# A change to a kernel

A Trainium2 kernel in raw Bass. Each change is traced through the code before it is run; then its result is given, and at the end why.

## The inputs

From the reference program:

~~~python
D_MODEL = 1024
BATCH = 1
SEQ = 2048
DEPTH = 1
D_MIX = D_MODEL
D_CONV = D_MIX // 2
D_REC = D_MIX - D_CONV
CONV_WIDTH = 31
REC_EXPAND = 128
REC_HEADS = D_REC // REC_EXPAND
REC_DK = REC_EXPAND
REC_DV = D_REC // REC_HEADS
CHUNK = 64
D_IN = 2 * D_CONV + 4 * D_REC
IN_SPLITS = (D_CONV, 2 * D_CONV, 2 * D_CONV + D_REC, 2 * D_CONV + 2 * D_REC, 2 * D_CONV + 3 * D_REC)
N_GROUPS = 4
EXPERTS_PER_GROUP = 8
N_EXPERTS = N_GROUPS * EXPERTS_PER_GROUP
TOP_K = 2
D_EXPERT = D_MODEL // 4
EXPERT_BLOCK = 128
EPS = 1e-6
kernel_name = "hybrid_conv_hgrn2_hmoe_adaln"
_drawn_inputs = setup_inputs
def setup_inputs(seed: int = 0) -> dict:
    key = jax.random.key(seed)
    ks = jax.random.split(key, 24)
    nrm = jax.random.normal
    f32 = jnp.float32
    L, D = DEPTH, D_MODEL
    return {
        "x": nrm(ks[0], (BATCH, SEQ, D), f32),
        "c": nrm(ks[1], (BATCH, D), f32),
        "w_ada": nrm(ks[2], (L, D, 6 * D), f32) * (0.5 * D ** -0.5),
        "b_ada": nrm(ks[3], (L, 6 * D), f32) * 0.01,
        "g_pre_mix": 1.0 + 0.01 * nrm(ks[4], (L, D), f32),
        "g_post_mix": 1.0 + 0.01 * nrm(ks[5], (L, D), f32),
        "w_in": nrm(ks[6], (L, D, D_IN), f32) * D ** -0.5,
        "dw_kernel": nrm(ks[7], (L, CONV_WIDTH, D_CONV), f32) * CONV_WIDTH ** -0.5,
        "dw_bias": nrm(ks[8], (L, D_CONV), f32) * 0.01,
        "conv_ln_gain": 1.0 + 0.01 * nrm(ks[9], (L, D_CONV), f32),
        "conv_ln_bias": nrm(ks[10], (L, D_CONV), f32) * 0.01,
        "lb_logits": nrm(ks[11], (L + 1, D_REC), f32) * 0.1,
        "rec_norm_gain": 1.0 + 0.01 * nrm(ks[12], (L, REC_DV), f32),
        "w_out": nrm(ks[13], (L, D_MIX, D), f32) * D_MIX ** -0.5,
        "g_pre_ffn": 1.0 + 0.01 * nrm(ks[14], (L, D), f32),
        "g_post_ffn": 1.0 + 0.01 * nrm(ks[15], (L, D), f32),
        "w_router_group": nrm(ks[16], (L, D, N_GROUPS), f32) * D ** -0.5,
        "b_router_group": nrm(ks[17], (L, N_GROUPS), f32) * 0.01,
        "w_router_expert": nrm(ks[18], (L, D, N_EXPERTS), f32) * D ** -0.5,
        "b_router_expert": nrm(ks[19], (L, N_EXPERTS), f32) * 0.01,
        "w_gate": nrm(ks[20], (L, N_EXPERTS, D, D_EXPERT), f32) * D ** -0.5,
        "w_up": nrm(ks[21], (L, N_EXPERTS, D, D_EXPERT), f32) * D ** -0.5,
        "w_down": nrm(ks[22], (L, N_EXPERTS, D_EXPERT, D), f32) * D_EXPERT ** -0.5,
    }
def setup_inputs(seed=0):
    import zlib
    import numpy as np
    out = dict(_drawn_inputs(seed))
    spreads = {}
    factors = {'g_post_mix': 3.306,
     'dw_bias': 2.996,
     'conv_ln_gain': 3.862,
     'conv_ln_bias': 3.623,
     'lb_logits': 3.434,
     'rec_norm_gain': 3.389,
     'g_post_ffn': 8.0,
     'b_router_expert': 2.958}
    for name, (base, spread) in spreads.items():
        noise = np.random.default_rng([zlib.crc32(name.encode()), seed]).standard_normal(out[name].shape)
        drawn = base * np.exp(spread * noise) if base else spread * noise
        out[name] = __import__('jax').numpy.asarray(drawn.astype(out[name].dtype))
    for name, factor in factors.items():
        out[name] = (out[name] * factor).astype(out[name].dtype)
    return out
~~~

## The kernel

This version passes the check below. Parts that the changes do not touch are left out, as marked.

~~~python
import concourse.bass as bass
from concourse import mybir
from contextlib import ExitStack
F32 = mybir.dt.float32
F32R = mybir.dt.float32r
I32 = mybir.dt.int32
U32 = mybir.dt.uint32
BF16 = mybir.dt.bfloat16
ALU = mybir.AluOpType
ACT = mybir.ActivationFunctionType
AX = mybir.AxisListType
P = 128
D = 1024
KD = D // P
SEQ = 2048
DC = 512
NCH = DC // P
# ... lines 18 to 20 left out
T = 512
NB = SEQ // T
NT = T // P
# ... lines 24 to 27 left out
FE = 256
# ... lines 29 to 42 left out
def wait(eng, sem, value):
    if isinstance(value, int) and value <= 0:
        return
    eng.wait_ge(sem, value)
# ... lines 47 to 49 left out
class Chain:
# ... lines 51 to 55 left out
    def sync(self):
        wait(self.eng, self.sem, self.base + self.n)
    def link(self, ins):
        self.step(ins)
        self.sync()
def mixer_phase(nc, ap, c):
    with ExitStack() as ctx:
        sb = lambda n, s, d=F32: ctx.enter_context(nc.sbuf_tensor(n, s, d))
# ... lines 64 to 71 left out
        hT_high, hT, hT_rest = c.hT_high, c.hT, c.hT_rest
        NSLOT = 3
# ... lines 74 to 79 left out
        xt_of = lambda t, i: (xres if t == 0 and i >= 2 else xt)[:, i % 2]
# ... lines 81 to 83 left out
        sq = u_all[:, 0:NCH * T].rearrange("p (k n) -> p k n", k=NCH)
# ... lines 85 to 92 left out
        ob = sb("ob", [P, 2, DC])
# ... lines 94 to 96 left out
        sums = sb("sums", [P, 48])
# ... lines 98 to 106 left out
        vec_in, mask_step, turned, cols_ready, cond_ready = (
            sem(n) for n in ("vec_in", "mask_step", "turned", "cols_ready", "cond_ready"))
# ... lines 109 to 113 left out
        GROUP = P // 4
# ... lines 115 to 125 left out
        x_rstd, x_normed, xT_ready, hT_ready = sem("x_rstd"), sem("x_normed"), sem("xT_ready"), sem("hT_ready")
# ... lines 127 to 132 left out
        y_ready, y_rstd, x1_ready, x1_rstd, xn_ready = sem("y_ready"), sem("y_rstd"), sem("x1_ready"), sem("x1_rstd"), sem("xn_ready")
# ... lines 134 to 142 left out
        oT_psum, yT_rec, yT_conv = sem("oT_psum"), sem("yT_rec"), sem("yT_conv")
# ... lines 144 to 189 left out
        def present(kind, at, t):
            if kind in TILE_WORK:
                return at[0] >= (2 if t == 0 else 0) and (t < NB or at[0] < 2)
            if kind in NEXT_WORK:
                return t < NB - 1
            if kind in FIRST_WORK:
                return t == 0
            if kind in LAST_WORK:
                return t == NB - (kind == "late")
            return t < NB
        TILE_WORK = ("y", "r", "l", "ysum", "x1sum", "rin", "ynorm", "x1norm", "logit")
        NEXT_WORK = ("T", "piece", "xsum", "raw", "high", "split", "xnorm", "input", "rest")
        FIRST_WORK = ("ada", "columns", "rows", "bias", "mods", "gains", "row", "bcopy")
        LAST_WORK = ("late", "last", "group", "expert")
# ... lines 204 to 210 stand in the diff
            kind, i, half = unit
            if kind == "T":
                return hT_raw[half], (t + 1) * NT + i + 1
            if kind == "y":
                return y_normed, 2 * tile_no(t, i) + half + 1
            if kind == "r":
# ... lines 217 to 228 left out
        def _(sp):
            def load_x(t, i):
                wait(sp, proj_ready, t * AU)
                if t > 0 and i >= 2:
                    sp.wait_ge(xT_ready, t * 2 * NT + 2 * (i - 2) + 2)
                sp.dma_start(xt_of(t, i), x_d[t * T + i * P:t * T + (i + 1) * P, :]).then_inc(x_landed(t, i)[0], 16)
            def load_piece(t, j):
                wait(sp, proj_ready, t * AU + 2 * (j - NSLOT) + 2)
# ... lines 237 to 258 left out
            sp.wait_ge(proj_ready, NB * AU)
# ... lines 260 to 266 left out
        def _(pool):
# ... lines 268 to 329 left out
            for s in x1_stored + xn_stored:
                pool.wait_ge(s, NB * 32)
            pool.wait_ge(y_cleared, (NTILES + 1) * 16)
        @block.tensor
        def _(pe):
            taken = {4: (cols_ready, 2), 5: (cols_ready, 2)}
            def take(kind, i, half, t):
                n = bank_of((kind, i, half), t)
                if n in taken:
                    pe.wait_ge(*taken[n])
                taken[n] = reader((kind, i, half), t)
                return bank[n]
# ... lines 342 to 369 left out
            def ada_columns(m):
# ... lines 371 to 374 left out
                if m == 5:
                    pe.wait_ge(masked, NB * NT)
# ... lines 377 to 391 left out
            def piece_half(t, n):
                j, half = n // 2, n % 2
                high, rest = piece_view(win_high[:, j % NSLOT]), piece_view(win_rest[:, j % NSLOT])
# ... lines 395 to 404 left out
                else:
                    for s in range(2):
                        tok = slice((2 * half + s) * P, (2 * half + s + 1) * P)
                        to = out[:, s * 256:(s + 1) * 256]
                        for k in range(KD):
                            nc.tensor.matmul(to, hT_high[:, k, tok], high[:, k, :], start=(k == 0), stop=False)
                            nc.tensor.matmul(to, hT_high[:, k, tok], rest[:, k, :], start=False, stop=False)
                            last = nc.tensor.matmul(to, hT_rest[:, k, tok], high[:, k, :], start=False, stop=(k == KD - 1))
                last.then_inc(proj_ready, 1)
            def first_quarter(n, s):
                pe.wait_ge(rest_ready, 1)
                pe.wait_ge(hT_ready, 2 * s + 2)
                out = take("A", n, 0, 0) if s == 0 else place("A", n, 0, 0)
                high, rest = piece_view(win_high[:, 0]), piece_view(win_rest[:, 0])
                cols, tok = slice(n * P, (n + 1) * P), slice(s * 256, (s + 1) * 256)
                for k in range(KD):
                    nc.tensor.matmul(out[:, tok], high[:, k, cols], hT_high[:, k, tok], start=(k == 0), stop=False)
                    nc.tensor.matmul(out[:, tok], high[:, k, cols], hT_rest[:, k, tok], start=False, stop=False)
                    last = nc.tensor.matmul(out[:, tok], rest[:, k, cols], hT_high[:, k, tok], start=False, stop=(k == KD - 1))
                if s == 1:
                    last.then_inc(proj_ready, 1)
            def project(t):
                for n in range(2, AU):
                    piece_half(t, n)
                    if t == 0 and n == 8:
# ... lines 430 to 445 stand in the diff
                    out = take("r", i, half, t)
                    for j in range(4):
                        k = half * 4 + j
                        last = nc.tensor.transpose(out[:, j * P:(j + 1) * P], xres[:, i % 2, k * P:(k + 1) * P], c.ident[:])
                    last.then_inc(rT_ready, 1)
            def logits(t, i):
                pe.wait_ge(rin_ready, 2 * tile_no(t, i) + 2)
                out = take("l", i, 0, t)
# ... lines 454 to 456 left out
            def mean(t):
                pe.wait_ge(conv_step, (t + 1) * CONV_STEPS)
                wait(pe, masked, t * NT)
# ... lines 460 to 462 left out
            def variance(t):
                wait(pe, o_saved, t * NT)
# ... lines 465 to 468 left out
            def scores(t, i):
                tok = slice(i * P, (i + 1) * P)
                if i == 0:
# ... lines 472 to 475 left out
                    wait(pe, yT_rec, t * NT)
# ... lines 477 to 519 left out
            def turn_outputs(t, i):
# ... lines 521 to 526 left out
                for h in range(NH):
                    last = nc.tensor.transpose(out[:, h * P:(h + 1) * P], ob[:, i % 2, h * P:(h + 1) * P], c.ident[:])
                last.then_inc(oT_psum, 1)
# ... lines 530 to 541 left out
            def bias_rows():
                pe.wait_ge(*taken[3])
                pe.wait_ge(bias_ready, 1)
                nc.tensor.matmul(bank[3][:, 0:NR], c.ones[0:1, :], c.brow[0:1, :], start=True, stop=True).then_inc(row_done, 1)
                taken[3] = mod_ready, 3
            FIRST = [("mean",), ("ada", 0), ("ada", 1), ("T", 0), ("var",), ("A", 0), ("T", 1), ("B", 0), ("O", 0), ("T", 2),
                     ("A", 1), ("columns",), ("B", 1), ("T", 3), ("O", 1), ("A", 2), ("oT", 0), ("B", 2), ("rows",),
# ... lines 549 to 559 stand in the diff
                     ("B", 3), ("r", 2), ("O", 3), ("l", 2), ("r", 3), ("oT", 2), ("oT", 3), ("l", 3)]
            TAIL = [("y", 0, 0), ("y", 0, 1), ("y", 1, 0), ("y", 1, 1), ("last",), ("r", 0), ("l", 0), ("r", 1), ("l", 1)]
            def steps(t):
                for kind, *at in FIRST if t == 0 else TAIL if t == NB else FINAL if t == NB - 1 else MIDDLE:
                    if not present(kind, at, t):
                        continue
                    if kind == "T":
                        turn_in(t + 1, *at)
                    elif kind == "piece":
                        piece_half(t + 1, *at)
                    elif kind in FIRST_WORK:
                        {"ada": ada_half, "columns": middle_columns, "rows": gain_rows, "bias": bias_rows}[kind](*at)
                    elif kind in LAST_WORK:
                        ada_columns(5)
                    else:
                        {"y": y_half, "r": router_turn, "l": logits, "mean": mean, "var": variance, "A": scores, "B": state_sums,
                         "O": outputs, "oT": turn_outputs}[kind](t, *at)
            pe.wait_ge(mask_step, 2)
            pe.wait_ge(vec_in, 16 * len(EARLY_VECS))
            nc.tensor.transpose(pS[:, 0:SPLIT_VEC], tmp[0:SPLIT_VEC, 0:P], c.ident[0:SPLIT_VEC, 0:SPLIT_VEC]).then_inc(turned, 1)
# ... lines 580 to 592 left out
            last.then_inc(turned, 1)
# ... lines 594 to 603 left out
            for t in range(NB):
                project(t)
                steps(t)
            steps(NB)
        @block.scalar
        def _(act):
            A = nc.scalar.activation
# ... lines 611 to 620 stand in the diff
                act.wait_ge(xT_ready, t * 2 * NT + 2 * i + 1)
                out = place("T", i, 0, t - 1)
                for k in range(4):
                    last = A(hT[:, k, i * P:(i + 1) * P], out[:, k * P:(k + 1) * P], ACT.Identity,
                             scale=c.scale1[:, k:k + 1], bias=c.shift1[:, k:k + 1])
                last.then_inc(hT_raw[0], 1)
            def high_input(t, i):
# ... lines 628 to 630 left out
                A(hT_high[:, :, tok], hT[:, :, tok], ACT.Copy).then_inc(hT_split, 1)
            def split_piece(t, j):
# ... lines 633 to 637 left out
                elif j == 2 and t > 0:
                    for s in xn_stored:
                        act.wait_ge(s, 32 * t - 16)
                else:
                    wait(act, proj_ready, t * AU + 2 * (j - NSLOT) + 2)
                A(win_high[:, j % NSLOT], win[:, j % NSLOT], ACT.Copy).then_inc(high_ready, 1)
            def gates(t):
                for j in range(NCH):
                    act.wait_ge(proj_ready, t * AU + 2 * j + 2)
                    if j == 0:
                        wait(act, ln_normed, t * NCH)
                    A(u[:, j, HALO:], bank[(2 * j + 1) % 4][:], ACT.Sigmoid).then_inc(gate_sig, 1)
                    split_piece(t, j + 2)
                for h in range(NH):
                    n = 8 + 2 * h
                    act.wait_ge(proj_ready, t * AU + n + 1)
                    if h == 0:
                        wait(act, o_ready, t * 2 * NT)
                        wait(act, keT_psum, t * NT)
# ... lines 657 to 661 left out
                for h in range(NH):
                    n = t * NH + h
                    act.wait_ge(q_parts, 3 * n + 3)
                    A(ki[:, h], ki[:, h], ACT.Identity, scale=c.oneless[:, h:h + 1], bias=c.lb[:, h:h + 1]).then_inc(forget_ready, 1)
                    act.wait_ge(forget_ready, n + 1)
                    act.wait_ge(q_gated, n + 1)
                    A(ke[:, h], ki[:, h], ACT.Identity, scale=-1.0, bias=c.ones[:, 0:1]).then_inc(ke_ready, 1)
# ... lines 669 to 677 left out
                for j in range(2):
                    for half in range(2):
                        n = 20 + 2 * j + half
                        act.wait_ge(proj_ready, t * AU + n + 1)
                        if n == 20:
                            wait(act, o_gated, t * NT)
# ... lines 684 to 686 left out
            def save_row(rows, p, columns, parts=(0, 1)):
                act.wait_ge(*rows_done(p))
                wait(act, ada_cols_done, columns)
# ... lines 690 to 694 left out
            def head_exps(t, h):
# ... lines 696 to 699 left out
                A(scr[:, 0:T], ki[:, h], ACT.Exp).then_inc(exp_ready, 1)
                A(decay[:, h], ki[:, h, CH - 1::CH], ACT.Exp).then_inc(exp_ready, 1)
                A(scr[:, T:2 * T], ki[:, h], ACT.Exp, scale=-1.0).then_inc(exp_ready, 1)
# ... lines 703 to 705 left out
            def y_sums(t, w):
                g = tile_no(t, w)
                ch = Chain(act, a_out, 7 * g)
                if w < 2:
                    act.wait_ge(proj_ready, min(t + 1, NB) * AU)
                s = sums[:, 8 + 2 * (w % 2):10 + 2 * (w % 2)]
                r = sums[:, 12 + w % 2:13 + w % 2]
                wait(act, x1_ready, g - 1)
                wait(act, logit_ready, g - 1)
                for half in range(2):
                    act.wait_ge(y_ready, 2 * g + half + 1)
                    ch.link(A(yt[:, w % 2, half * 512:(half + 1) * 512], place("y", w, half, t)[:], ACT.Square,
                              accum_out=s[:, half:half + 1]))
                ch.link(A(r, s[:, 0:1], ACT.Identity, bias=s[:, 1:2]))
                ch.link(A(r, r, ACT.Ln, bias=c.epsc[:], scale=1.0 / D))
                A(r, r, ACT.Exp, scale=-0.5).then_inc(y_rstd, 1)
            def x1_sums(t, w):
# ... lines 723 to 730 left out
                A(r, r, ACT.Ln, bias=c.epsc[:], scale=1.0 / D).then_inc(x1_rstd, 1)
                act.wait_ge(x1_rstd, 2 * g + 1)
                A(r, r, ACT.Exp, scale=-0.5).then_inc(x1_rstd, 1)
            def router_in(t, w):
                g = tile_no(t, w)
                act.wait_ge(x1_stored[w % 2], t * 32 + 16 * (w // 2))
                for half in range(2):
                    act.wait_ge(rT_ready, 2 * g + half + 1)
                    A(yt[:, w % 2, half * 512:(half + 1) * 512], place("r", w, half, t)[:], ACT.Copy).then_inc(rin_ready, 1)
            def squares(t, k):
                act.wait_ge(centred, t * NCH + k + 1)
                A(sq[:, k, :], cv[:, k], ACT.Square).then_inc(squared, 1)
            def variance(t):
                act.wait_ge(var_ready, t + 1)
                A(sq[:, 0, :], pO[:], ACT.Ln, bias=c.epsc[:], scale=1.0 / DC).then_inc(a_ln, 1)
                act.wait_ge(a_ln, 5 * t + 1)
                A(sq[:, 0, :], sq[:, 0, :], ACT.Exp, scale=-0.5).then_inc(ln_rstd, 1)
            def conv_gate(t):
                for k in range(NCH):
                    act.wait_ge(ln_normed, t * NCH + k + 1)
                    A(cv[:, k], cv[:, k], ACT.Silu, scale=col("conv_ln_gain", k), bias=col("conv_ln_bias", k)).then_inc(ln_out, 1)
# ... lines 752 to 757 left out
            def square_outputs(t, i):
                act.wait_ge(o_saved, t * NT + i + 1)
                wait(act, o_ms, t * NT + i)
                A(tmp[:], ob[:, i % 2], ACT.Square).then_inc(o_squared, 1)
            def outputs_rstd(t, i):
                ch = Chain(act, a_ln, 5 * t + 1 + i)
                own = sums[:, 32 + 4 * i:36 + 4 * i]
                act.wait_ge(o_ms, t * NT + i + 1)
                ch.link(A(own, own, ACT.Ln, bias=c.epsc[:], scale=1.0 / P))
                A(own, own, ACT.Exp, scale=-0.5).then_inc(o_rstd, 1)
            def save_turned(t, i):
                act.wait_ge(oT_psum, t * NT + i + 1)
                wait(act, y_ready, 2 * (t * NT + i) - 2)
                A(yT[:, i % 2, NH:, :], (pT, pD)[i % 2][:].rearrange("p (h n) -> p h n", h=NH), ACT.Copy,
                  scale=col("rec_norm_gain", 0)).then_inc(yT_rec, 1)
            FIRST = [("ln", 0), ("ln", 1), ("ln", 2), ("end", 0), ("exps", 0), ("xsum", 0), ("ln", 3), ("sq", 0), ("exps", 1),
                     ("end", 1), ("xsum", 1), ("exps", 2), ("end", 2), ("sq", 1), ("raw", 0), ("row",), ("end", 3),
                     ("sq", 2), ("exps", 3), ("sq", 3), ("split", 0), ("xsum", 2), ("high", 0), ("key", 0), ("var",),
                     ("raw", 1), ("raw", 2), ("xsum", 3), ("osq", 0), ("key", 1), ("gate",), ("high", 1), ("orstd", 0),
                     ("osq", 1), ("key", 2), ("turned", 0), ("raw", 3), ("orstd", 1), ("turned", 1), ("ysum", 2),
# ... lines 778 to 791 stand in the diff
                     ("orstd", 0), ("x1sum", 1), ("key", 2), ("turned", 0), ("rin", 1), ("osq", 1), ("orstd", 1),
                     ("turned", 1), ("ysum", 2), ("x1sum", 2), ("osq", 2), ("key", 3), ("orstd", 2), ("ysum", 3),
                     ("rin", 2), ("x1sum", 3), ("osq", 3), ("orstd", 3), ("rin", 3), ("turned", 2), ("turned", 3)]
            TAIL = [("ysum", 0), ("x1sum", 0), ("ysum", 1), ("rin", 0), ("x1sum", 1), ("rin", 1)]
            def steps(t):
                for kind, *at in FIRST if t == 0 else TAIL if t == NB else FINAL if t == NB - 1 else MIDDLE:
                    if not present(kind, at, t):
                        continue
                    if kind in NEXT_WORK:
                        {"xsum": x_sums, "raw": raw_input, "high": high_input, "split": split_piece}[kind](t + 1, *at)
                    elif kind in FIRST_WORK:
                        save_row(bank[0:2], 9, 3)
                    else:
                        {"ln": log_forget, "exps": head_exps, "end": end_exp, "sq": squares, "var": variance, "gate": conv_gate,
                         "ysum": y_sums, "x1sum": x1_sums, "rin": router_in, "key": save_keys, "osq": square_outputs,
                         "orstd": outputs_rstd, "turned": save_turned}[kind](t, *at)
# ... lines 808 to 833 left out
        def _(dve):
            V = nc.vector
            def norm_in(t, i):
                dve.wait_ge(x_rstd, t * NT + i + 1)
                V.tensor_scalar(xt_of(t, i), xt_of(t, i), sums[:, i:i + 1], None, ALU.mult).then_inc(x_normed, 1)
            def ada_sums(m, halves=(0, 1)):
                if m in (2, 5):
                    dve.wait_ge(proj_ready, AU if m == 2 else NB * AU)
                for half in halves:
# ... lines 843 to 846 left out
                        if half == 0 and k == 0:
                            ins = V.tensor_scalar(ada_acc[m], w, factor, None, ALU.mult)
                        else:
                            mod_chain.sync()
                            ins = V.scalar_tensor_tensor(out=ada_acc[m], in0=w, scalar=factor, in1=ada_acc[m],
                                                         op0=ALU.mult, op1=ALU.add)
                        mod_chain.step(ins)
# ... lines 854 to 859 stand in the diff
                    k = 4 + j
                    last = V.tensor_scalar(hT[:, k, i * P:(i + 1) * P], out[:, j * P:(j + 1) * P],
                                           c.scale1[:, k:k + 1], c.shift1[:, k:k + 1], ALU.mult, ALU.add)
                last.then_inc(hT_raw[1], 1)
            def rest_of_input(t, i):
                dve.wait_ge(hT_split, t * NT + i + 1)
                tok = slice(i * P, (i + 1) * P)
                V.tensor_tensor(hT_rest[:, :, tok], hT[:, :, tok], hT_high[:, :, tok].bitcast(F32),
# ... lines 868 to 871 left out
            def conv(t):
# ... lines 873 to 877 left out
                def taps(pair, w0, w1):
                    for w in range(w0, w1):
                        for j in pair:
                            if w == 0:
                                dve.wait_ge(u_ready, t * NCH + j + 1)
                                wait(dve, yT_conv, t * NT)
# ... lines 884 to 892 left out
                wait(dve, ln_normed, t * NCH)
# ... lines 894 to 932 left out
            def scan(t, h):
                dve.wait_ge(logf_ready, t * NH + h + 1)
                V.tensor_tensor_scan(ki[:, h], c.restart[:], ki[:, h], 0.0, ALU.mult, ALU.add).then_inc(b_ready, 1)
            def to_end(t, h):
# ... lines 937 to 941 left out
                V.tensor_tensor(tmp[:].rearrange("p (n k) -> p n k", k=CH),
                                b3[:, :, CH - 1:CH].to_broadcast([P, T // CH, CH]), b3, ALU.subtract).then_inc(diff_ready, 1)
            def decayed(t, h):
# ... lines 945 to 947 left out
                V.tensor_tensor(qd[:, h], qd[:, h], scr[:, 0:T], ALU.mult).then_inc(exp_used, 1)
                dve.wait_ge(exp_ready, 3 * n + 3)
                dve.wait_ge(diff_ready, n + 1)
                V.tensor_tensor(ki[:, h], ke[:, h], scr[:, T:2 * T], ALU.mult).then_inc(exp_used, 1)
# ... lines 952 to 954 left out
            def y_norm(t, w):
                g = tile_no(t, w)
                dve.wait_ge(y_rstd, g + 1)
                wait(dve, x1_stored[w % 2], 16 * (2 * t - 1 + w // 2))
# ... lines 959 to 966 left out
            def x1_norm(t, w):
                dve.wait_ge(x1_rstd, 2 * tile_no(t, w) + 2)
                V.tensor_scalar(xres[:, w % 2], yt[:, w % 2], sums[:, 14 + w % 2:15 + w % 2], None, ALU.mult).then_inc(xn_ready, 1)
            def save_logits(t, w):
                g = tile_no(t, w)
                dve.wait_ge(logit_ready, g + 1)
                V.tensor_tensor(c.logits[:, g, :],
                                place("l", w, 0, t)[:, 0:NR], c.brow[:], ALU.add).then_inc(logit_saved, 1)
            def centre(t):
# ... lines 976 to 979 left out
            def scale_conv(t):
                dve.wait_ge(ln_rstd, t + 1)
                for k in range(NCH):
                    V.tensor_tensor(cv[:, k], cv[:, k], sq[:, 0, :], ALU.mult).then_inc(ln_normed, 1)
            def place_conv(t, i):
                wait(dve, y_ready, 2 * (t * NT + i) - 2)
# ... lines 986 to 988 left out
            def mask(t, i):
# ... lines 990 to 993 left out
            def next_state(t, i, s):
                m = 2 * i + s
                dve.wait_ge(dstate_ready, t * 2 * NT + 2 * i + 2)
                wait(dve, state_ready, t * 2 * NT + m)
                if s == 1:
                    dve.wait_ge(o_ready, 2 * (t * NT + i + 1))
                for h in range(NH):
                    hc = slice(h * P, (h + 1) * P)
                    last = V.scalar_tensor_tensor(out=c.state[:, 1 - s, hc], in0=c.state[:, s, hc],
                                                  scalar=decay[:, h, m:m + 1], in1=(pD, pT)[s][:, hc], op0=ALU.mult, op1=ALU.add)
                last.then_inc(state_ready, 1)
            def save_outputs(t, i):
# ... lines 1006 to 1015 stand in the diff
                V.tensor_reduce(sums[:, 32 + 4 * i:36 + 4 * i], tmp[:].rearrange("p (h n) -> p h n", h=NH), axis=AX.X, op=ALU.add).then_inc(o_ms, 1)
            def gate_outputs(t, i):
                dve.wait_ge(o_rstd, t * NT + i + 1)
                dve.wait_ge(g_parts, (t + 1) * 4)
                for h in range(NH):
                    hc = slice(h * P, (h + 1) * P)
                    last = V.scalar_tensor_tensor(out=ob[:, i % 2, hc], in0=ob[:, i % 2, hc], scalar=sums[:, 32 + 4 * i + h:33 + 4 * i + h],
                                                  in1=gs[:, i, hc], op0=ALU.mult, op1=ALU.mult)
                last.then_inc(o_gated, 1)
            FIRST = [("scan", 0), ("scan", 1), ("diff", 0), ("centre",), ("head", 0), ("diff", 1), ("xnorm", 0), ("scan", 2),
                     ("head", 1), ("diff", 2), ("scan", 3), ("xnorm", 1), ("head", 2), ("diff", 3), ("ada", 0),
                     ("raw", 0), ("head", 3), ("ada", 1), ("state", 0, 0), ("mask", 0), ("raw", 1), ("xnorm", 2),
                     ("state", 0, 1), ("scale",), ("osave", 0), ("mask", 1), ("raw", 2), ("xnorm", 3), ("oms", 0),
                     ("state", 1, 0), ("mods",), ("state", 1, 1), ("osave", 1), ("gateo", 0), ("raw", 3), ("oms", 1),
                     ("mask", 2), ("state", 2, 0), ("gateo", 1), ("place", 0), ("gains",), ("rest", 0), ("input", 0),
                     ("input", 1), ("osave", 2), ("place", 1), ("state", 2, 1), ("input", 2), ("ynorm", 2),
# ... lines 1032 to 1048 stand in the diff
                     ("ynorm", 1), ("mask", 1), ("osave", 0), ("state", 1, 0), ("oms", 0), ("gateo", 0),
                     ("state", 1, 1), ("logit", 0), ("osave", 1), ("x1norm", 1), ("mask", 2), ("state", 2, 0),
                     ("place", 1), ("oms", 1), ("gateo", 1), ("logit", 1), ("state", 2, 1), ("ynorm", 2), ("osave", 2),
                     ("x1norm", 2), ("mask", 3), ("oms", 2), ("gateo", 2), ("place", 2), ("state", 3, 0), ("ynorm", 3),
                     ("osave", 3), ("logit", 2), ("x1norm", 3), ("oms", 3), ("state", 3, 1), ("gateo", 3),
                     ("logit", 3), ("place", 3), ("late", 1)]
            TAIL = [("group",), ("ynorm", 0), ("x1norm", 0), ("expert",), ("ynorm", 1), ("x1norm", 1), ("last",), ("logit", 0), ("logit", 1)]
            def steps(t):
                for kind, *at in FIRST if t == 0 else TAIL if t == NB else FINAL if t == NB - 1 else MIDDLE:
                    if not present(kind, at, t):
                        continue
                    if kind in NEXT_WORK:
                        {"xnorm": norm_in, "raw": modulate, "input": rest_of_input, "rest": rest_of_piece}[kind](t + 1, *at)
                    elif kind in FIRST_WORK:
                        {"ada": lambda half: ada_sums(2, (half,)), "mods": modulation, "gains": gains,
                         "bcopy": bias_to_rows}[kind](*at)
                    elif kind in LAST_WORK:
                        {"late": lambda half: ada_sums(5, (half,)), "last": last_gain, "group": first_groups, "expert": first_experts}[kind](*at)
                    else:
                        {"scan": scan, "diff": to_end, "head": decayed, "centre": centre, "scale": scale_conv, "mask": mask,
                         "state": next_state, "osave": save_outputs, "oms": output_squares, "gateo": gate_outputs, "place": place_conv,
# ... lines 1070 to 1101 left out
            def first_groups():
                dve.wait_ge(ln_normed, NB * NCH)
# ... lines 1104 to 1114 left out
            dve.wait_ge(turned, 1)
# ... lines 1116 to 1124 left out
            dve.wait_ge(turned, 2)
# ... lines 1126 to 1174 left out
    link(V.scalar_tensor_tensor(out=c.e8[0][:, rows], in0=c.e8[2][:, rows], scalar=-1e30, in1=c.e8[0][:, rows], op0=ALU.mult, op1=ALU.add))
# ... lines 1176 to 1180 left out
def first_max(nc, c, link, values, best, diff, cand, onehot, rows, n):
    V, tiles = nc.vector, rows.stop - rows.start
    best, index, diff, cand, onehot = best[:, rows], c.t16[1][:, rows], diff[:, rows], cand[:, rows], onehot[:, rows]
    wide = lambda a: a.unsqueeze(2).to_broadcast([P, tiles, n])
    link(V.tensor_reduce(best, values, axis=AX.X, op=ALU.max))
# ... lines 1186 to 1188 left out
    link(V.tensor_reduce(index, cand, axis=AX.X, op=ALU.min))
# ... lines 1190 to 1192 left out
def routing_stage(nc, ap, c):
    with ExitStack() as ctx:
        sb = lambda n, s, d=F32: ctx.enter_context(nc.sbuf_tensor(n, s, d))
# ... lines 1196 to 1198 left out
        GROUP, NEAR = 8, 20
        lane, blk, turn_of = sb("lane", [P, P], BF16), sb("blk", [P, TAB], BF16), sb("turn_of", [P, NA], BF16)
        here, after, beyond = sb("here", [P, 1]), sb("after", [P, 1]), sb("beyond", [P, 1])
# ... lines 1202 to 1254 left out
    def route_scalar(act):
        A = nc.scalar.activation
# ... lines 1257 to 1270 left out
        def place(q):
            part = slice(GROUP * q, GROUP * q + GROUP)
            act.wait_ge(equal_ready, q + 1)
            A(at_blk[:, part, 0], at_blk[:, part, 0], ACT.Copy, scale=here[:]).then_inc(table_ready, 1)
# ... lines 1275 to 1284 left out
        A(at_row[:, NEAR:NA], at_row[:, NEAR:NA], ACT.Relu, scale=-1.0, bias=c.ones[:, 0:1]).then_inc(table_ready, 1)
# ... lines 1286 to 1303 left out
        for first, past, tables, rows in ((0, 8, 1, 2), (8, 16, 2, 3), (NEAR, 24, 4, 3), (16, NEAR, 4, 4), (24, NA, 5, 4)):
# ... lines 1305 to 1314 left out
    def route_vector(dve):
# ... lines 1316 to 1347 left out
        def row_table(first, past):
            V.tensor_tensor(at_row[:, first:past], lane[:].unsqueeze(1).to_broadcast([P, past - first, P]),
                            bc(parts[:, 0, first:past], P), ALU.is_equal).then_inc(row_ready, 1)
        for q in range(NA // GROUP):
            part = slice(GROUP * q, GROUP * q + GROUP)
            L(V.tensor_tensor(at_blk[:, part, 0], blk[:].unsqueeze(1).to_broadcast([P, GROUP, TAB]),
                              bc(parts[:, 1, part], TAB), ALU.is_equal))
            V.tensor_tensor(at_blk[:, part, 1], at_blk[:, part, 0], bc(turn_of[:, part], TAB), ALU.mult).then_inc(equal_ready, 1)
# ... lines 1356 to 1431 left out
def expert_stage(nc, ap, c):
# ... lines 1433 to 1435 left out
    QK = 2
# ... lines 1437 to 1446 left out
    hT = sb("hTe", [P, FE // P, P])
# ... lines 1448 to 1452 left out
    py = [psum("py0"), psum("py1")]
# ... lines 1454 to 1460 left out
    h_turned, hT_ready, y_ready, y_saved = sem("h_turned"), sem("hT_e"), sem("y_e"), sem("y_saved")
# ... lines 1462 to 1468 left out
    def expert_sync(sp):
# ... lines 1470 to 1478 left out
        def next_down(r, s):
            e = expert_at(r + WSLOTS)
            wait_apart(sp, y_ready, 2 * end_of(r) + 1, sp_passed)
# ... lines 1482 to 1554 left out
    def expert_tensor(pe):
# ... lines 1556 to 1574 left out
        def down(b):
# ... lines 1576 to 1579 left out
            for half in range(2):
# ... lines 1581 to 1583 left out
                last.then_inc(y_ready, 1)
# ... lines 1585 to 1594 left out
        pe.sem_inc(y_ready, 1)
# ... lines 1596 to 1616 left out
    def expert_scalar(act):
        A = nc.scalar.activation
# ... lines 1619 to 1633 left out
        def gate(b, s):
# ... lines 1635 to 1638 left out
        def save(b, s, half, times):
            act.wait_ge(y_ready, 2 * b + 2 + half)
# ... lines 1641 to 1643 left out
            A(yb[:, s, half * 512:(half + 1) * 512], py[half][:], ACT.Copy, scale=c.row_weight[:, s:s + 1]).then_inc(y_saved, 1)
# ... lines 1645 to 1685 left out
    def expert_vector(dve):
        V = nc.vector
        def rest_of_weights(b, slot, q):
            dve.wait_ge(w_high_ready, 4 * b + q + 1)
            part = slice(QK * q, QK * q + QK)
            V.tensor_tensor(w_rest[:, part, :], c.wgu[:, bass.ds(slot, 1), part, :].rearrange("p a k n -> p (a k) n"),
                            w_high[:, part, :].bitcast(F32), ALU.subtract).then_inc(w_rest_ready, 1)
# ... lines 1693 to 1700 left out
        def rest_of_input(b, half):
            dve.wait_ge(x_high_ready, 2 * b + half + 1)
            part = slice(4 * half, 4 * half + 4)
            V.tensor_tensor(x_rest[:, part, :], x_raw[:, part, :], x_high[:, part, :].bitcast(F32), ALU.subtract).then_inc(x_rest_ready, 1)
# ... lines 1705 to 1707 left out
        def save_hidden(b):
            dve.wait_ge(h_turned, b + 1)
            V.tensor_copy(hT[:].rearrange("p a b -> p (a b)"), ph[:, 0:FE]).then_inc(hT_ready, 1)
# ... lines 1711 to 1748 left out
def combine_stage(nc, ap, c, out):
# ... lines 1750 to 1784 left out
    def combine_scalar(act):
        A = nc.scalar.activation
# ... lines 1787 to 1792 left out
        for g, group in enumerate(GROUPS):
            part = slice(group[0], group[-1] + 1)
            for i in group:
                act.wait_ge(y_in[i], 16)
                A(junk[i - group[0]], y_tile(i), ACT.Square, accum_out=ss[:, i:i + 1]).then_inc(squared, 1)
            act.wait_ge(squared, group[-1] + 1)
            A(rstd[:, part], ss[:, part], ACT.Ln, bias=c.epsc[:], scale=1.0 / D).then_inc(logged, 1)
            act.wait_ge(logged, g + 1)
            A(rstd[:, part], rstd[:, part], ACT.Exp, scale=-0.5).then_inc(rstd_ready, 1)
            for i in group:
                if i in ON_PE:
# ... lines 1804 to 1807 left out
                    A(rstd_diag(n), c.ident[:], ACT.Copy, scale=rstd[:, i:i + 1]).then_inc(diag_made, 1)
# ... lines 1809 to 1834 left out
    def combine_vector(dve):
# ... lines 1836 to 1838 left out
        def scale(n):
# ... lines 1840 to 1860 left out
def build(nc, ap, out):
    c = Kept()
    c.mixer_sems = []
    with ExitStack() as ctx:
        sb = lambda n, s, d=F32: ctx.enter_context(nc.sbuf_tensor(n, s, d))
# ... lines 1866 to 1886 left out
        with ExitStack() as projected:
            c.hT_high = projected.enter_context(nc.sbuf_tensor("hT_high", [P, KD, T], F32R))
            with nc.sbuf_tensor("hT", [P, KD, T], F32) as c.hT:
                pass
            c.hT_rest = projected.enter_context(nc.sbuf_tensor("hT_operand", [P, KD, T], F32R))
# ... lines 1892 to 1967 left out
~~~

## The check

Each version is built for the chip and then run in the instruction-level simulator with its race detector on. The run must end, and the outputs must be finite and agree with the reference within bounds. A version can fail by a data race, a semaphore race, a deadlock, NaN or inf, wrong values, a read of memory that it has not written, or a refusal by the build. The simulator fills memory that was never written with NaN and refuses most reads of bytes that still belong to an earlier tile. The race detector takes semaphore waits and drains, with what follows from them, as order. Queue order serves between TensorE's matmuls and transposes, except in the row-tile case below; on another engine it does not order a compute instruction's write after an earlier compute instruction's read, whatever the distance. It also counts as data races, when nothing orders them, two engines on one PSUM bank and 32-partition quadrant, reads included; two matmuls from different row tiles of one tiling mode into one bank and quadrant; and two Pool instructions in which different Q7 cores both read or both write the same 16 partitions, the cores being counted from each operand's start partition. A wait on an engine's compute instruction covers its earlier compute instructions. Most reads of SBUF or PSUM bytes last written under another tensor's name are refused, padding included.

## Change 1, to the kernel above

~~~diff
--- before.py
+++ after.py
@@ -204,7 +204,7 @@
         def bank_of(unit, t):
             kind, i, half = unit
             if kind == "T":
-                return 2 * (1 if i == 3 else i) + half if t < 0 else 2 + half
+                return 2 * (1 if i == 3 else i) + half if t < 0 else 2 + half if t == 0 or i % 2 == 0 else half
             return i % 4 if kind == "A" else 2 * (i % 2) + half
         place = lambda kind, i, half, t: bank[bank_of((kind, i, half), t)]
         def reader(unit, t):
@@ -430,16 +430,18 @@
                         late_rows()
                     if t == 0 and n == 20:
                         ada_columns(3)
-            def y_half(t, w, half):
-                if half == 0:
+            def y_half(t, w, half, part=None):
+                first, final = part in (None, 0), part in (None, 1)
+                if half == 0 and first:
                     pe.wait_ge(wo_in, 16)
                     pe.wait_ge(yT_rec, tile_no(t, w) + 1)
                     pe.wait_ge(yT_conv, tile_no(t, w) + 1)
-                out = take("y", w, half, t)
-                for k in range(KD):
+                out = take("y", w, half, t) if first else place("y", w, half, t)
+                for k in range(0 if first else KD // 2, KD if final else KD // 2):
                     last = nc.tensor.matmul(out[:], yT[:, w % 2, k, :], wo[:, k, half * 512:(half + 1) * 512],
                                             start=(k == 0), stop=(k == KD - 1))
-                last.then_inc(y_ready, 1)
+                if final:
+                    last.then_inc(y_ready, 1)
             def router_turn(t, i):
                 pe.wait_ge(xn_ready, tile_no(t, i) + 1)
                 for half in range(2):
@@ -549,11 +551,11 @@
                      ("O", 2), ("oT", 1), ("y", 2, 0), ("y", 2, 1), ("bias",), ("A", 3), ("y", 3, 0), ("y", 3, 1),
                      ("B", 3), ("r", 2), ("O", 3), ("l", 2), ("piece", 0), ("r", 3), ("oT", 2), ("oT", 3), ("l", 3),
                      ("piece", 1)]
-            MIDDLE = [("y", 0, 0), ("T", 0), ("mean",), ("T", 1), ("y", 0, 1), ("T", 2), ("var",), ("T", 3), ("y", 1, 0),
-                     ("y", 1, 1), ("A", 0), ("B", 0), ("O", 0), ("r", 0), ("A", 1), ("B", 1), ("l", 0), ("O", 1),
-                     ("A", 2), ("oT", 0), ("r", 1), ("B", 2), ("l", 1), ("y", 2, 0), ("oT", 1), ("O", 2), ("y", 2, 1),
-                     ("y", 3, 0), ("A", 3), ("y", 3, 1), ("B", 3), ("r", 2), ("O", 3), ("l", 2), ("piece", 0),
-                     ("r", 3), ("oT", 2), ("oT", 3), ("l", 3), ("piece", 1)]
+            MIDDLE = [("y", 0, 0), ("mean",), ("y", 0, 1), ("var",), ("y", 1, 0), ("A", 0), ("y", 1, 1, 0), ("B", 0),
+                      ("y", 1, 1, 1), ("O", 0), ("A", 1), ("r", 0), ("B", 1), ("l", 0), ("O", 1), ("T", 0), ("A", 2),
+                      ("oT", 0), ("B", 2), ("T", 1), ("r", 1), ("l", 1), ("y", 2, 0), ("oT", 1), ("O", 2), ("T", 2),
+                      ("y", 2, 1), ("y", 3, 0), ("A", 3), ("y", 3, 1), ("B", 3), ("T", 3), ("O", 3), ("r", 2),
+                      ("oT", 2), ("r", 3), ("l", 2), ("piece", 0), ("oT", 3), ("l", 3), ("piece", 1)]
             FINAL = [("y", 0, 0), ("mean",), ("y", 0, 1), ("var",), ("y", 1, 0), ("y", 1, 1), ("A", 0), ("B", 0), ("O", 0),
                      ("r", 0), ("A", 1), ("B", 1), ("l", 0), ("O", 1), ("A", 2), ("oT", 0), ("r", 1), ("B", 2),
                      ("l", 1), ("y", 2, 0), ("oT", 1), ("O", 2), ("y", 2, 1), ("y", 3, 0), ("A", 3), ("y", 3, 1),
@@ -611,10 +613,9 @@
             logs = lambda: act.preload_act_table_set("natural_log_exp_and_others")
             def x_sums(t, i):
                 ch = Chain(act, a_norm, t * 2 * NT + 2 * i)
-                if i == 0:
-                    wait(act, oT_psum, (t - 1) * NT)
                 act.wait_ge(*x_landed(t, i))
-                ch.link(A(ob[:].rearrange("p a n -> p (a n)"), xt_of(t, i), ACT.Square, accum_out=sums[:, i:i + 1]))
+                ch.link(A(hT[:, :, i * P:(i + 1) * P], xt_of(t, i).rearrange("p (k n) -> p k n", k=KD), ACT.Square,
+                          accum_out=sums[:, i:i + 1]))
                 ch.link(A(sums[:, i:i + 1], sums[:, i:i + 1], ACT.Ln, bias=c.epsc[:], scale=1.0 / D))
                 A(sums[:, i:i + 1], sums[:, i:i + 1], ACT.Exp, scale=-0.5).then_inc(x_rstd, 1)
             def raw_input(t, i):
@@ -778,14 +779,15 @@
                      ("high", 2), ("key", 3), ("high", 3), ("x1sum", 2), ("osq", 2), ("ysum", 3), ("rin", 2),
                      ("x1sum", 3), ("orstd", 2), ("osq", 3), ("orstd", 3), ("rin", 3), ("turned", 2), ("split", 1),
                      ("turned", 3)]
-            MIDDLE = [("ln", 0), ("xsum", 0), ("xsum", 1), ("ln", 1), ("ln", 2), ("raw", 0), ("end", 0), ("exps", 0), ("xsum", 2),
-                     ("raw", 1), ("sq", 0), ("sq", 1), ("sq", 2), ("xsum", 3), ("sq", 3), ("raw", 2), ("exps", 1),
-                     ("end", 1), ("raw", 3), ("ln", 3), ("exps", 2), ("end", 2), ("var",), ("ysum", 0), ("exps", 3),
-                     ("end", 3), ("gate",), ("key", 0), ("x1sum", 0), ("ysum", 1), ("key", 1), ("rin", 0), ("osq", 0),
-                     ("high", 0), ("orstd", 0), ("x1sum", 1), ("key", 2), ("turned", 0), ("rin", 1), ("osq", 1),
-                     ("high", 1), ("orstd", 1), ("high", 2), ("split", 0), ("turned", 1), ("ysum", 2), ("x1sum", 2),
-                     ("high", 3), ("osq", 2), ("key", 3), ("orstd", 2), ("ysum", 3), ("rin", 2), ("x1sum", 3),
-                     ("osq", 3), ("orstd", 3), ("rin", 3), ("split", 1), ("turned", 2), ("turned", 3)]
+            MIDDLE = [("ln", 0), ("ln", 1), ("ln", 2), ("end", 0), ("exps", 0), ("sq", 0), ("sq", 1), ("sq", 2),
+                      ("sq", 3), ("exps", 1), ("end", 1), ("ln", 3), ("exps", 2), ("end", 2), ("var",), ("ysum", 0),
+                      ("exps", 3), ("end", 3), ("xsum", 0), ("gate",), ("key", 0), ("x1sum", 0), ("xsum", 1),
+                      ("ysum", 1), ("key", 1), ("rin", 0), ("osq", 0), ("orstd", 0), ("x1sum", 1), ("raw", 0),
+                      ("key", 2), ("turned", 0), ("osq", 1), ("raw", 1), ("rin", 1), ("orstd", 1), ("high", 0),
+                      ("turned", 1), ("high", 1), ("xsum", 2), ("ysum", 2), ("raw", 2), ("x1sum", 2), ("xsum", 3),
+                      ("osq", 2), ("high", 2), ("orstd", 2), ("split", 0), ("key", 3), ("ysum", 3), ("raw", 3),
+                      ("x1sum", 3), ("rin", 2), ("high", 3), ("osq", 3), ("rin", 3), ("orstd", 3), ("turned", 2),
+                      ("split", 1), ("turned", 3)]
             FINAL = [("ln", 0), ("ln", 1), ("ln", 2), ("end", 0), ("exps", 0), ("sq", 0), ("sq", 1), ("sq", 2), ("sq", 3),
                      ("exps", 1), ("end", 1), ("ln", 3), ("exps", 2), ("end", 2), ("var",), ("ysum", 0), ("exps", 3),
                      ("end", 3), ("gate",), ("key", 0), ("x1sum", 0), ("ysum", 1), ("key", 1), ("rin", 0), ("osq", 0),
@@ -854,6 +856,7 @@
                     mod_chain.sync()
                     dve.sem_inc(ada_summed, 1)
             def modulate(t, i):
+                dve.wait_ge(x_rstd, t * NT + i + 1)
                 out = place("T", i, 1, t - 1)
                 dve.wait_ge(xT_ready, t * 2 * NT + 2 * i + 2)
                 for j in range(4):
@@ -1006,10 +1009,8 @@
                 dve.wait_ge(o_ready, 2 * (t * NT + i + 1))
                 if i >= 2:
                     dve.wait_ge(oT_psum, t * NT + i - 1)
-                elif t < NB - 1:
-                    dve.wait_ge(x_rstd, (t + 2) * NT)
                 else:
-                    dve.wait_ge(oT_psum, t * NT)
+                    wait(dve, oT_psum, t * NT)
                 V.tensor_copy(ob[:, i % 2], pO[:]).then_inc(o_saved, 1)
             def output_squares(t, i):
                 dve.wait_ge(o_squared, t * NT + i + 1)
@@ -1032,17 +1033,17 @@
                      ("x1norm", 2), ("bcopy",), ("place", 2), ("oms", 2), ("place", 3), ("mask", 3), ("state", 3, 0),
                      ("input", 3), ("ynorm", 3), ("logit", 2), ("state", 3, 1), ("x1norm", 3), ("osave", 3),
                      ("gateo", 2), ("oms", 3), ("gateo", 3), ("rest", 1), ("logit", 3)]
-            MIDDLE = [("xnorm", 0), ("scan", 0), ("xnorm", 1), ("diff", 0), ("raw", 0), ("centre",), ("xnorm", 2), ("raw", 1),
-                     ("head", 0), ("scan", 1), ("diff", 1), ("xnorm", 3), ("raw", 2), ("scan", 2), ("head", 1),
-                     ("diff", 2), ("raw", 3), ("scan", 3), ("head", 2), ("diff", 3), ("scale",), ("head", 3),
-                     ("ynorm", 0), ("mask", 0), ("state", 0, 0), ("place", 0), ("x1norm", 0), ("state", 0, 1),
-                     ("ynorm", 1), ("mask", 1), ("osave", 0), ("state", 1, 0), ("oms", 0), ("gateo", 0),
-                     ("state", 1, 1), ("logit", 0), ("osave", 1), ("x1norm", 1), ("mask", 2), ("state", 2, 0),
-                     ("input", 0), ("place", 1), ("oms", 1), ("input", 1), ("gateo", 1), ("input", 2), ("logit", 1),
-                     ("state", 2, 1), ("ynorm", 2), ("osave", 2), ("rest", 0), ("x1norm", 2), ("mask", 3), ("oms", 2),
-                     ("input", 3), ("gateo", 2), ("place", 2), ("state", 3, 0), ("ynorm", 3), ("osave", 3),
-                     ("logit", 2), ("x1norm", 3), ("oms", 3), ("state", 3, 1), ("gateo", 3), ("logit", 3),
-                     ("place", 3), ("rest", 1)]
+            MIDDLE = [("scan", 0), ("diff", 0), ("centre",), ("head", 0), ("scan", 1), ("diff", 1), ("scan", 2),
+                      ("head", 1), ("diff", 2), ("scan", 3), ("head", 2), ("diff", 3), ("scale",), ("head", 3),
+                      ("ynorm", 0), ("mask", 0), ("state", 0, 0), ("place", 0), ("x1norm", 0), ("xnorm", 0),
+                      ("state", 0, 1), ("ynorm", 1), ("mask", 1), ("osave", 0), ("xnorm", 1), ("state", 1, 0),
+                      ("oms", 0), ("gateo", 0), ("state", 1, 1), ("logit", 0), ("osave", 1), ("x1norm", 1),
+                      ("raw", 0), ("mask", 2), ("state", 2, 0), ("oms", 1), ("raw", 1), ("place", 1), ("gateo", 1),
+                      ("logit", 1), ("input", 0), ("state", 2, 1), ("xnorm", 2), ("osave", 2), ("input", 1),
+                      ("raw", 2), ("ynorm", 2), ("rest", 0), ("oms", 2), ("x1norm", 2), ("input", 2), ("xnorm", 3),
+                      ("mask", 3), ("gateo", 2), ("place", 2), ("ynorm", 3), ("state", 3, 0), ("raw", 3),
+                      ("x1norm", 3), ("osave", 3), ("state", 3, 1), ("oms", 3), ("logit", 2), ("input", 3),
+                      ("gateo", 3), ("logit", 3), ("place", 3), ("rest", 1)]
             FINAL = [("scan", 0), ("diff", 0), ("late", 0), ("centre",), ("head", 0), ("scan", 1), ("diff", 1), ("scan", 2),
                      ("head", 1), ("diff", 2), ("scan", 3), ("head", 2), ("diff", 3), ("scale",), ("head", 3),
                      ("ynorm", 0), ("mask", 0), ("state", 0, 0), ("place", 0), ("x1norm", 0), ("state", 0, 1),
~~~

### Trace

1. Hunks in diff order.
- `bank_of`: for kind "T" with t >= 1 and i odd, banks 0/1 instead of 2/3.
- PE `y_half`: optional `part`, splitting k 0..3 from k 4..7; touches a y bank and `y_ready`.
- PE `MIDDLE`: T0..T3 moved late, y(1,1) in two parts, oT2, r3 and l2 reordered.
- Scalar `x_sums`: the wait on `oT_psum` removed; the Square dump moves from `ob` to `hT[:, :, tok i]`.
- Scalar `MIDDLE`: xsum, raw, high, split and others reordered.
- Vector `modulate`: new wait on `x_rstd`.
- Vector `save_outputs`: for i < 2 the `x_rstd` wait is replaced by `oT_psum >= t*NT`.
- Vector `MIDDLE`: reordered.
`MIDDLE` runs for t = 1 and 2 (NB = 4).

2. Banks of "T". In `steps(t)` T work is for tile t+1, and `place("T", i, 0, t - 1)` in `raw_input` yields the same step index that `reader` counts with `(t + 1) * NT + i + 1`. At t = 1: T0 and T2 use banks 2/3, T1 and T3 banks 0/1. Before T0, bank 2 held y(1,0) and bank 3 y(1,1), both released by `y_normed`. Before T1, bank 0 held l0 and bank 1 r0's second half. `take` waits on each recorded reader. Scalar reads half 0 and Vector half 1, so they sit in different banks. This closes.

3. Split y. `("y", 1, 1, 0)` calls `y_half(t, 1, 1, 0)`: takes bank 3, runs k = 0..3 with start at k = 0. B0 runs between, then part 1 uses `place`, k = 4..7, stop at 7, and only there `y_ready` rises. Could another first matmul clear bank 3's bits between the parts? Only B0 lies between, and it is not a `bank_of` kind: its sums are read from `pD`/`pT`. `present` looks at `at[0]` = 1 and admits the unit. This closes for the printed banks.

4. The new Square dump. `hT` and `hT_rest` share bytes: `c.hT` is allocated and freed, then "hT_operand" follows. Does `x_sums(t+1, i)` overwrite operands that the projection of tile t still reads? It waits `x_landed(t, i)`; `load_x` for tile t+1 first waits `proj_ready` at (t+1)*AU, which is every projection of tiles 0..t. That covers PE's reads and, through them, Vector's in-place subtraction. The columns are token block i only, so later dumps do not touch blocks already modulated. The shapes are [P, 8, 128] on both sides. Closed by `wait(sp, proj_ready, t * AU)`.

5. Dump against modulation. Scalar's own overwrite in `raw_input` follows chain links that waited for the Square. Vector writes k = 4..7 in `modulate`; the added `dve.wait_ge(x_rstd, t * NT + i + 1)` meets an increment by the Exp issued after the linked Square. Closed by that line.

6. `ob`. At t = 1, i = 0, the previous user of slot 0 is chunk 2 of tile 0, turned by PE. `wait(dve, oT_psum, 4)` covers all four turns. At t = 0 the wait vanishes, and the previous x dump is no longer in `ob`. Uses of `ob` in the left-out setup lines cannot be checked. Among printed lines it closes.

7. Queue interlock, t = 1, up to A2. PE: y(0,*), mean, var, y(1,0), A0, then y(1,1), B0, O0. ynorm0 needs Scalar's ysum0; both precede anything depending on A0. T0 needs xnorm0, from xsum0, and banks freed by ynorm1. Scalar's raw0 needs T0, ahead of A2 on PE; Scalar has raw0 before key2. These advance. `load_x(t, 2)` now waits for the later T0; the rest of the SP queue is left out, so whether anything needed earlier stands behind it is not shown.

8. From A2 on. T1 waits logit0 and rin0, both earlier. r1 (banks 2/3) needs Scalar's and Vector's raw0. Scalar: turned0, osq1, raw1, rin1, orstd1. Vector: oms1 comes before raw1 and gateo1, and osq1 before orstd1. gateo1 gives oT1, then Scalar reaches turned1, high1, xsum2. xsum2 gives xnorm2, then osave2 and T2; y(2,1) follows; ysum2 then raw2 on Scalar. These advance.

9. The next stretch, from the new lists.
Scalar: `("ysum", 2), ("raw", 2), ("x1sum", 2), ("xsum", 3), ("osq", 2), ("high", 2), ("orstd", 2), ("split", 0), ("key", 3)`.
Vector: `("raw", 2), ("ynorm", 2), ("rest", 0), ("oms", 2), ("x1norm", 2)`.
Does "rest" 0 get its data? It is `rest_of_piece(t+1, 0)`, the remainder of piece 0 after its high part. The high part is written by `split_piece`: `A(win_high[:, j % NSLOT], win[:, j % NSLOT], ACT.Copy).then_inc(high_ready, 1)`. Pieces 0 and 1 of the next tile are split only by the "split" steps; `gates` splits j + 2, that is 2 and up. So Vector's rest 0 must await Scalar's split 0. The body of `rest_of_piece` is left out, but its operand exists only after that Copy.

10. What precedes split 0 on Scalar? `outputs_rstd(t, 2)`: `act.wait_ge(o_ms, t * NT + i + 1)`, at t = 1 the value 7. The only printed increment of `o_ms` is the `tensor_reduce` in `output_squares`, one per oms, and seven are reached only at oms 2 of t = 1. On Vector oms 2 stands after rest 0. So Scalar's split 0 waits behind orstd 2, orstd 2 for oms 2, oms 2 stands behind rest 0, and rest 0 waits for split 0. The Trainium skill's PSUM page gives these engines strict FIFO queues, so neither can pass its stalled entry.

11. Could a different count meet the wait? `o_ms` after tile 0 is 4, and oms 0 and 1 make it 6, not 7. For rest 0, `high_ready` at this moment holds tile 0's and tile 1's pieces, while the piece needed belongs to tile 2. In the removed lists split 0 preceded osq 2 and orstd 2 on Scalar, while rest 0 also preceded oms 2 on Vector; there the order is acyclic. In `FIRST` split 0 comes before osq 0. The new list alone closes the cycle.

12. Remaining places. PE's `piece` 0 needs `rest` 0 and is never reached at t = 1. Later pairs, such as rest 1 (last on Vector) against split 1, show no cycle: orstd 3 before split 1 needs oms 3, which precedes rest 1.

13. Weighing. The banks, the split accumulation, the `hT` dump and the `ob` wait close on printed lines. The Scalar/Vector cycle in the first `MIDDLE` pass occurs on every schedule; its one unprinted link is the wait inside `rest_of_piece`, without which the subtraction would race with the Copy. The forecast is a hang at t = 1.

Verdict before the run: it deadlocks (chance of passing: 4 in 100).

### Result

The version deadlocked.

~~~text
DeadlockException: Deadlock detected!
simulate(): machine quiescent with 13 timeline(s) still parked — deadlock:
  Core 0: DVE waits for ACT, ACT waits for DVE.
  The program has branches, so an instruction said to be still to come may never run.
  Core 0: DVE is stuck at I-8164 (TensorTensor, kernel.py:874): high_ready (Sem144) is 24 and must be >= 25. ACT I-6164 (Activation, kernel.py:644) would add 1, but comes 3 instructions after I-6159, where ACT is stuck; 23 more instructions would add to it.
  Core 0: ACT is stuck at I-6159 (Activation, kernel.py:767): o_ms (Sem189) is 6 and must be >= 7. DVE I-8166 (TensorReduce, kernel.py:1017) would add 1, but comes 1 instruction after I-8164, where DVE is stuck; 9 more instru
~~~

## Trying a fix

Step 10 found it: DVE's rest 0 waits for `high_ready` 25 from ACT's split 0, while orstd 2, ahead of split 0, waits for `o_ms` 7 from oms 2 behind rest 0. The repair must put split 0 before orstd 2, as the old list did.

~~~diff
--- before.py
+++ after.py
@@ -786,5 +786,5 @@
                       ("key", 2), ("turned", 0), ("osq", 1), ("raw", 1), ("rin", 1), ("orstd", 1), ("high", 0),
                       ("turned", 1), ("high", 1), ("xsum", 2), ("ysum", 2), ("raw", 2), ("x1sum", 2), ("xsum", 3),
-                      ("osq", 2), ("high", 2), ("orstd", 2), ("split", 0), ("key", 3), ("ysum", 3), ("raw", 3),
+                      ("osq", 2), ("high", 2), ("split", 0), ("orstd", 2), ("key", 3), ("ysum", 3), ("raw", 3),
                       ("x1sum", 3), ("rin", 2), ("high", 3), ("osq", 3), ("rin", 3), ("orstd", 3), ("turned", 2),
                       ("split", 1), ("turned", 3)]
~~~

All that Scalar runs before split 0 needs only Vector work ahead of rest 0, such as osave 2, raw 2 and ynorm 2. Then `high_ready` reaches 25, oms 2 follows and orstd 2 gets its 7. No count changes. The later lists trace without a cycle on printed waits. The risk is a race of the moved Square dump, or a wait in a left-out body, that the hang hid; passing is likelier than not. Chance of passing: 76 in 100.

The patched version passed the check.

The run confirms that the cycle is gone and shows no second fault; the patched version was not run on a chip. The patch cures the fault and keeps every hunk of the change, giving up only the new place of split 0: orstd 2 now queues behind it. "must put split 0 before orstd 2" is too strong, since moving `("rest", 0)` behind `("oms", 2)` on Vector would break the same cycle.

## Why change 1 failed

A wait cannot be met by an increment queued behind an instruction that itself depends on that wait. The rule follows from the two in-order queues. The new Scalar list put `("split", 0)` behind `("orstd", 2)`. Before the change it stood ahead of `("osq", 2)` and `("orstd", 2)`, so Vector could run `("rest", 0)` ahead of `("oms", 2)` without a cycle.

A chip would likely hang too (not run): the semaphore waits are the kernel's own, and the Trainium skill's PSUM page describes the ScalarE and VectorE queues as strict FIFO.

The trace in hindsight. Steps 9 to 11 decided it, and they hold.

Step 9 rested on the left-out body of `rest_of_piece` and inferred its wait from the operand; the message's wait on `high_ready` settles that. Step 6 left unprinted uses of `ob` open, and step 7 the rest of the SP queue. The patched version's pass shows that neither fails there in the simulator. No second fault was named.

To carry over. When per-engine step lists are reordered by hand, follow each wait to its increment, through the steps queued ahead of that increment and the waits they make on any engine, and check that the path never comes back to a step queued behind the first wait.
